# Moving the sample branch's sparse-attention transposes and new-token product into the latent phase's tail, with new PSUM bank assignments and a revised row-weighting schedule in the prompt phase

A Trainium2 kernel in raw Bass, reviewed for correctness before it was run.

## The reference

~~~python
import math
import jax, jax.numpy as jnp
from jax import lax
import numpy as np
D_MODEL = 1024
BATCH = 1
SEQ = 512
DEPTH = 1
DEC_BATCH = 8
DEC_SEQ = 8
PAST_LEN = 4096
PAGE_SIZE = 128
N_META = 16
MLA_HEADS = 8
MLA_NOPE = 64
MLA_ROPE = 32
MLA_V = 64
MLA_KV_LORA = 256
MLA_Q_LORA = 768
MLA_SCALE = (MLA_NOPE + MLA_ROPE) ** -0.5
DSA_HEADS = 8
DSA_HEAD_DIM = 64
DSA_SCALE = DSA_HEAD_DIM ** -0.5
IDX_HEADS = 8
IDX_DIM = 64
TOPK_MAX = 256
D_FF = 2816
CONV_W = 3
ROPE_THETA = 10000.0
EPS = 1e-6
Q_BLOCK = 128
NEG_INF = -1e30
MIX_SIZES = (MLA_Q_LORA, MLA_KV_LORA, MLA_ROPE,
             DSA_HEADS * DSA_HEAD_DIM, DSA_HEADS * DSA_HEAD_DIM, DSA_HEADS * DSA_HEAD_DIM,
             IDX_HEADS * IDX_DIM, IDX_DIM, IDX_HEADS, D_MODEL, D_MODEL)
D_IN = (MLA_Q_LORA + MLA_KV_LORA + MLA_ROPE + 3 * DSA_HEADS * DSA_HEAD_DIM
        + IDX_HEADS * IDX_DIM + IDX_DIM + IDX_HEADS + 2 * D_MODEL)
kernel_name = 'mla_dsa_gated_hybrid_step'
def rms_norm(x, g):
    xf = x.astype(jnp.float32)
    y = xf * lax.rsqrt(jnp.mean(xf * xf, axis=-1, keepdims=True) + EPS)
    return (y * g.astype(jnp.float32)).astype(x.dtype)
def rope(x, pos):
    half = x.shape[-1] // 2
    inv_freq = 1.0 / (ROPE_THETA ** (jnp.arange(half, dtype=jnp.float32) / half))
    ang = pos.astype(jnp.float32)[:, None] * inv_freq[None, :]
    cos = jnp.cos(ang)[:, None, :]
    sin = jnp.sin(ang)[:, None, :]
    xf = x.astype(jnp.float32)
    x1, x2 = xf[..., :half], xf[..., half:]
    return jnp.concatenate([x1 * cos - x2 * sin, x2 * cos + x1 * sin], axis=-1).astype(x.dtype)
def project_mixers(h, pos, lw):
    B, L, _ = h.shape
    z = jnp.einsum('bld,de->ble', h, lw['w_in'])
    cuts = [int(c) for c in np.cumsum(MIX_SIZES)[:-1]]
    c_q, c_kv, k_pe, q_b, k_b, v_b, q_i, k_i, w_i, gate_a, gate_b = jnp.split(z, cuts, axis=-1)
    q = jnp.einsum('blc,chd->blhd', rms_norm(c_q, lw['g_q']), lw['w_uq'])
    q_lat = jnp.einsum('blhn,chn->blhc', q[..., :MLA_NOPE], lw['w_uk'])
    q_pe = rope(q[..., MLA_NOPE:], pos)
    c_kv = rms_norm(c_kv, lw['g_kv'])
    k_pe = rope(k_pe[:, :, None, :], pos)[:, :, 0]
    q_b = rope(q_b.reshape(B, L, DSA_HEADS, DSA_HEAD_DIM), pos)
    k_b = rope(k_b.reshape(B, L, DSA_HEADS, DSA_HEAD_DIM), pos)
    v_b = v_b.reshape(B, L, DSA_HEADS, DSA_HEAD_DIM)
    q_i = rope(q_i.reshape(B, L, IDX_HEADS, IDX_DIM), pos)
    k_i = rope(k_i[:, :, None, :], pos)[:, :, 0]
    w_i = w_i * (IDX_HEADS ** -0.5)
    return (q_lat, q_pe, q_b, q_i, w_i), (c_kv, k_pe, k_b, v_b, k_i), (gate_a, gate_b)
def mla_attend(q_lat, q_pe, q_pos, c_kv, k_pe, w_uv):
    s = jnp.einsum('bqhc,bkc->bhqk', q_lat, c_kv) + jnp.einsum('bqhr,bkr->bhqk', q_pe, k_pe)
    s = s.astype(jnp.float32) * MLA_SCALE
    k_pos = jnp.arange(c_kv.shape[1])
    s = jnp.where(k_pos[None, None, None, :] <= q_pos[None, None, :, None], s, NEG_INF)
    p = jax.nn.softmax(s, axis=-1).astype(c_kv.dtype)
    o_lat = jnp.einsum('bhqk,bkc->bqhc', p, c_kv)
    o = jnp.einsum('bqhc,chv->bqhv', o_lat, w_uv)
    return o.reshape(o.shape[0], o.shape[1], MLA_HEADS * MLA_V)
def indexer_topk(q_i, w_i, q_pos, k_i, topk):
    s = jnp.einsum('bqhd,bkd->bqhk', q_i, k_i).astype(jnp.float32) * (IDX_DIM ** -0.5)
    score = jnp.einsum('bqhk,bqh->bqk', jax.nn.relu(s), w_i.astype(jnp.float32))
    k_pos = jnp.arange(k_i.shape[1])
    score = jnp.where(k_pos[None, None, :] <= q_pos[None, :, None], score, NEG_INF)
    _, idx = lax.top_k(score, topk)
    return idx
def dsa_attend(q, q_pos, k_sel, v_sel, idx):
    s = jnp.einsum('bqhd,bqshd->bhqs', q, k_sel).astype(jnp.float32) * DSA_SCALE
    valid = idx <= q_pos[None, :, None]
    s = jnp.where(valid[:, None], s, NEG_INF)
    p = jax.nn.softmax(s, axis=-1).astype(v_sel.dtype)
    o = jnp.einsum('bhqs,bqshd->bqhd', p, v_sel)
    return o.reshape(o.shape[0], o.shape[1], DSA_HEADS * DSA_HEAD_DIM)
def gather_rows(rows, idx):
    return jax.vmap(lambda rb, ib: rb[ib])(rows, idx)
def gather_selected(pool, page_table, new_rows, idx, past_len):
    B = idx.shape[0]
    in_past = idx < past_len
    ip = jnp.minimum(idx, past_len - 1)
    phys = jnp.take_along_axis(page_table, (ip // PAGE_SIZE).reshape(B, -1), axis=1).reshape(idx.shape)
    from_pool = pool[phys, ip % PAGE_SIZE]
    inew = jnp.clip(idx - past_len, 0, new_rows.shape[1] - 1)
    from_new = gather_rows(new_rows, inew)
    return jnp.where(in_past[..., None, None], from_pool, from_new)
def merge_branches(x, mla_o, dsa_o, gate_a, gate_b, lw):
    o = (jax.nn.sigmoid(gate_a) * jnp.einsum('blv,vd->bld', mla_o, lw['w_br_a'])
         + jax.nn.sigmoid(gate_b) * jnp.einsum('blv,vd->bld', dsa_o, lw['w_br_b']))
    return x + jnp.einsum('bld,de->ble', o, lw['w_o'])
def conv_ffn(h, conv_state, lw):
    L = h.shape[1]
    g = jnp.einsum('bld,df->blf', h, lw['w_ffn_g'])
    u = jnp.einsum('bld,df->blf', h, lw['w_ffn_u'])
    gp = jnp.concatenate([conv_state.astype(g.dtype), g], axis=1)
    gc = lw['ffn_conv_b'] + lw['ffn_conv_w'][0] * gp[:, 0:L]
    for j in range(1, CONV_W):
        gc = gc + lw['ffn_conv_w'][j] * gp[:, j:j + L]
    out = jnp.einsum('blf,fd->bld', jax.nn.silu(gc) * u, lw['w_ffn_d'])
    return out, gp[:, L:]
def prompt_layer(x, lw):
    B, L, _ = x.shape
    pos = jnp.arange(L)
    h = rms_norm(x, lw['norm1_g'])
    (q_lat, q_pe, q_b, q_i, w_i), (c_kv, k_pe, k_b, v_b, k_i), (gate_a, gate_b) = project_mixers(h, pos, lw)
    topk = min(TOPK_MAX, L // 4)
    nb = -(-L // Q_BLOCK)
    lpad = nb * Q_BLOCK
    def to_blocks(a):
        a = jnp.pad(a, [(0, 0), (0, lpad - L)] + [(0, 0)] * (a.ndim - 2))
        return jnp.moveaxis(a.reshape((B, nb, Q_BLOCK) + a.shape[2:]), 1, 0)
    def from_blocks(a):
        return jnp.moveaxis(a, 0, 1).reshape(B, lpad, a.shape[-1])[:, :L]
    def block(args):
        ql, qp, qb, qi, wi, qpos = args
        mla_o = mla_attend(ql, qp, qpos, c_kv, k_pe, lw['w_uv'])
        idx = indexer_topk(qi, wi, qpos, k_i, topk)
        dsa_o = dsa_attend(qb, qpos, gather_rows(k_b, idx), gather_rows(v_b, idx), idx)
        return mla_o, dsa_o
    q_pos_blocks = jnp.arange(lpad).reshape(nb, Q_BLOCK)
    mla_o, dsa_o = lax.map(block, (to_blocks(q_lat), to_blocks(q_pe), to_blocks(q_b),
                                   to_blocks(q_i), to_blocks(w_i), q_pos_blocks))
    x = merge_branches(x, from_blocks(mla_o), from_blocks(dsa_o), gate_a, gate_b, lw)
    zero_state = jnp.zeros((B, CONV_W - 1, D_FF), x.dtype)
    f, conv_new = conv_ffn(rms_norm(x, lw['norm2_g']), zero_state, lw)
    x = x + f
    return x, (c_kv, k_pe, k_b, v_b, k_i, conv_new)
def sample_layer(x, pool_ckv, pool_kpe, pool_k, pool_v, pool_ik, conv_state, page_table, lw):
    B, T, _ = x.shape
    past_len = page_table.shape[1] * PAGE_SIZE
    pos = past_len + jnp.arange(T)
    h = rms_norm(x, lw['norm1_g'])
    (q_lat, q_pe, q_b, q_i, w_i), (c_kv, k_pe, k_b, v_b, k_i), (gate_a, gate_b) = project_mixers(h, pos, lw)
    def paged_rows(pool):
        g = pool[page_table]
        return g.reshape((B, past_len) + pool.shape[2:])
    ckv_all = jnp.concatenate([paged_rows(pool_ckv).astype(c_kv.dtype), c_kv], axis=1)
    kpe_all = jnp.concatenate([paged_rows(pool_kpe).astype(k_pe.dtype), k_pe], axis=1)
    ik_all = jnp.concatenate([paged_rows(pool_ik).astype(k_i.dtype), k_i], axis=1)
    mla_o = mla_attend(q_lat, q_pe, pos, ckv_all, kpe_all, lw['w_uv'])
    topk = min(TOPK_MAX, (past_len + T) // 4)
    idx = indexer_topk(q_i, w_i, pos, ik_all, topk)
    k_sel = gather_selected(pool_k.astype(k_b.dtype), page_table, k_b, idx, past_len)
    v_sel = gather_selected(pool_v.astype(v_b.dtype), page_table, v_b, idx, past_len)
    dsa_o = dsa_attend(q_b, pos, k_sel, v_sel, idx)
    x = merge_branches(x, mla_o, dsa_o, gate_a, gate_b, lw)
    f, conv_new = conv_ffn(rms_norm(x, lw['norm2_g']), conv_state, lw)
    x = x + f
    return x, (c_kv, k_pe, k_b, v_b, k_i, conv_new)
def setup_inputs(seed: int = 0) -> dict:
    key = jax.random.key(seed)
    ks = jax.random.split(key, 32)
    n_pages = PAST_LEN // PAGE_SIZE
    n_used = DEC_BATCH * n_pages
    n_pool = n_used + n_used // 4
    nrm = jax.random.normal
    f32 = jnp.float32
    page_table = jax.random.permutation(ks[0], n_pool)[:n_used].reshape(DEC_BATCH, n_pages).astype(jnp.int32)
    return {
        'x_prompt': nrm(ks[1], (BATCH, SEQ, D_MODEL), f32),
        'x_sample': nrm(ks[2], (DEC_BATCH, DEC_SEQ, D_MODEL), f32),
        'cache_mla_ckv': nrm(ks[3], (DEPTH, n_pool, PAGE_SIZE, MLA_KV_LORA), f32),
        'cache_mla_kpe': nrm(ks[4], (DEPTH, n_pool, PAGE_SIZE, MLA_ROPE), f32),
        'cache_dsa_k': nrm(ks[5], (DEPTH, n_pool, PAGE_SIZE, DSA_HEADS, DSA_HEAD_DIM), f32),
        'cache_dsa_v': nrm(ks[6], (DEPTH, n_pool, PAGE_SIZE, DSA_HEADS, DSA_HEAD_DIM), f32),
        'cache_idx_k': nrm(ks[7], (DEPTH, n_pool, PAGE_SIZE, IDX_DIM), f32),
        'state_ffn_conv': nrm(ks[8], (DEPTH, DEC_BATCH, CONV_W - 1, D_FF), f32),
        'page_table': page_table,
        'meta_tokens': nrm(ks[9], (N_META, D_MODEL), f32),
        'norm1_g': 1.0 + 0.02 * nrm(ks[10], (DEPTH, D_MODEL), f32),
        'w_in': nrm(ks[11], (DEPTH, D_MODEL, D_IN), f32) * D_MODEL ** -0.5,
        'g_q': 1.0 + 0.02 * nrm(ks[12], (DEPTH, MLA_Q_LORA), f32),
        'g_kv': 1.0 + 0.02 * nrm(ks[13], (DEPTH, MLA_KV_LORA), f32),
        'w_uq': nrm(ks[14], (DEPTH, MLA_Q_LORA, MLA_HEADS, MLA_NOPE + MLA_ROPE), f32) * MLA_Q_LORA ** -0.5,
        'w_uk': nrm(ks[15], (DEPTH, MLA_KV_LORA, MLA_HEADS, MLA_NOPE), f32) * MLA_KV_LORA ** -0.5,
        'w_uv': nrm(ks[16], (DEPTH, MLA_KV_LORA, MLA_HEADS, MLA_V), f32) * MLA_KV_LORA ** -0.5,
        'w_br_a': nrm(ks[17], (DEPTH, MLA_HEADS * MLA_V, D_MODEL), f32) * (MLA_HEADS * MLA_V) ** -0.5,
        'w_br_b': nrm(ks[18], (DEPTH, DSA_HEADS * DSA_HEAD_DIM, D_MODEL), f32) * (DSA_HEADS * DSA_HEAD_DIM) ** -0.5,
        'w_o': nrm(ks[19], (DEPTH, D_MODEL, D_MODEL), f32) * D_MODEL ** -0.5,
        'norm2_g': 1.0 + 0.02 * nrm(ks[20], (DEPTH, D_MODEL), f32),
        'w_ffn_g': nrm(ks[21], (DEPTH, D_MODEL, D_FF), f32) * D_MODEL ** -0.5,
        'w_ffn_u': nrm(ks[22], (DEPTH, D_MODEL, D_FF), f32) * D_MODEL ** -0.5,
        'ffn_conv_w': nrm(ks[23], (DEPTH, CONV_W, D_FF), f32) * CONV_W ** -0.5,
        'ffn_conv_b': 0.02 * nrm(ks[24], (DEPTH, D_FF), f32),
        'w_ffn_d': nrm(ks[25], (DEPTH, D_FF, D_MODEL), f32) * D_FF ** -0.5,
        'final_g': 1.0 + 0.02 * nrm(ks[26], (D_MODEL,), f32),
    }
def reference(x_prompt, x_sample, cache_mla_ckv, cache_mla_kpe, cache_dsa_k, cache_dsa_v, cache_idx_k,
              state_ffn_conv, page_table, meta_tokens, norm1_g, w_in, g_q, g_kv, w_uq, w_uk, w_uv,
              w_br_a, w_br_b, w_o, norm2_g, w_ffn_g, w_ffn_u, ffn_conv_w, ffn_conv_b, w_ffn_d, final_g):
    B = x_prompt.shape[0]
    meta = jnp.broadcast_to(meta_tokens[None].astype(x_prompt.dtype), (B, N_META, x_prompt.shape[-1]))
    xp = jnp.concatenate([meta, x_prompt], axis=1)
    xs = x_sample
    new_p = []
    new_s = []
    for l in range(DEPTH):
        lw = {'norm1_g': norm1_g[l], 'w_in': w_in[l], 'g_q': g_q[l], 'g_kv': g_kv[l], 'w_uq': w_uq[l],
              'w_uk': w_uk[l], 'w_uv': w_uv[l], 'w_br_a': w_br_a[l], 'w_br_b': w_br_b[l], 'w_o': w_o[l],
              'norm2_g': norm2_g[l], 'w_ffn_g': w_ffn_g[l], 'w_ffn_u': w_ffn_u[l],
              'ffn_conv_w': ffn_conv_w[l], 'ffn_conv_b': ffn_conv_b[l], 'w_ffn_d': w_ffn_d[l]}
        xp, rows_p = prompt_layer(xp, lw)
        xs, rows_s = sample_layer(xs, cache_mla_ckv[l], cache_mla_kpe[l], cache_dsa_k[l], cache_dsa_v[l],
                                  cache_idx_k[l], state_ffn_conv[l], page_table, lw)
        new_p.append(rows_p)
        new_s.append(rows_s)
    y_prompt = rms_norm(xp, final_g)[:, N_META:]
    y_sample = rms_norm(xs, final_g)
    new_ckv_p = jnp.stack([r[0] for r in new_p], axis=0)
    new_kpe_p = jnp.stack([r[1] for r in new_p], axis=0)
    new_k_p = jnp.stack([r[2] for r in new_p], axis=0)
    new_v_p = jnp.stack([r[3] for r in new_p], axis=0)
    new_ik_p = jnp.stack([r[4] for r in new_p], axis=0)
    new_conv_p = jnp.stack([r[5] for r in new_p], axis=0)
    new_ckv_s = jnp.stack([r[0] for r in new_s], axis=0)
    new_kpe_s = jnp.stack([r[1] for r in new_s], axis=0)
    new_k_s = jnp.stack([r[2] for r in new_s], axis=0)
    new_v_s = jnp.stack([r[3] for r in new_s], axis=0)
    new_ik_s = jnp.stack([r[4] for r in new_s], axis=0)
    new_conv_s = jnp.stack([r[5] for r in new_s], axis=0)
    return (y_prompt, y_sample, new_ckv_p, new_kpe_p, new_k_p, new_v_p, new_ik_p, new_conv_p,
            new_ckv_s, new_kpe_s, new_k_s, new_v_s, new_ik_s, new_conv_s)
_drawn_inputs = setup_inputs
def setup_inputs(seed=0):
    import zlib
    import numpy as np
    out = dict(_drawn_inputs(seed))
    spreads = {}
    factors = {'cache_mla_ckv': 3.596,
     'cache_mla_kpe': 6.594,
     'norm1_g': 2.888,
     'g_q': 8.0,
     'g_kv': 2.684,
     'norm2_g': 2.9,
     'ffn_conv_b': 5.522,
     'final_g': 2.787}
    for name, (base, spread) in spreads.items():
        noise = np.random.default_rng([zlib.crc32(name.encode()), seed]).standard_normal(out[name].shape)
        drawn = base * np.exp(spread * noise) if base else spread * noise
        out[name] = __import__('jax').numpy.asarray(drawn.astype(out[name].dtype))
    for name, factor in factors.items():
        out[name] = (out[name] * factor).astype(out[name].dtype)
    return out
~~~

## The kernel before

This version passed the check below.

Parts that the change does not touch are left out, as marked.

~~~python
from contextlib import ExitStack
import numpy as np
import concourse.bass as bass
import concourse.mybir as mybir
F32 = mybir.dt.float32
I32 = mybir.dt.int32
U32 = mybir.dt.uint32
ACT = mybir.ActivationFunctionType
ALU = mybir.AluOpType
AX = mybir.AxisListType
D = 1024
KD = D // 128
NP = 528
NM = 16
NB = 8
NT = 8
NS = NB * NT
H = 8
PAST = 4096
PAGE = 128
NPG = PAST // PAGE
QL, KVL, PE_, HD = 768, 256, 32, 64
FF = 2816
NF = FF // 128
EPS = 1e-6
NEG = -1e30
TAKEN = -3e38
DUMMY = 3e38
MLA_SCALE = 96.0 ** -0.5
DSA_SCALE = 64.0 ** -0.5
TOPK_P = 132
TOPK_S = 256
NTILE = 5
TW = [128, 128, 128, 128, 80]
NCOL = 592
LAST = 576
UP_A = 376
UP_B = NCOL - UP_A
C_CQ, C_CKV, C_KPE, C_QB, C_KB, C_VB, C_QI, C_KI, C_WI, C_GA, C_GB = (
    0, 768, 1024, 1056, 1568, 2080, 2592, 3104, 3168, 3176, 4200)
SHARED = {name: sem for sem, names in {
# ... lines 42 to 55 left out
class Signals:
# ... lines 57 to 60 left out
    def sem(self, signal):
        name = SHARED.get(signal, signal)
        if name not in self.sems:
            self.sems[name] = self.ctx.enter_context(self.nc.semaphore(name))
# ... lines 65 to 98 left out
def trunk(nc, I, O, scratch, events):
    ctx = ExitStack()
    with ctx:
        S = Signals(nc, ctx, events)
        sem, tick, upto, same, last = S.sem, S.tick, S.upto, S.same, S.last
        mem = ctx.enter_context(nc.sbuf_tensor("mem", [128, 53200], F32))
        PS = ctx.enter_context(nc.psum_tensor("PS", [128, 8, 512], F32))
        K = Region(mem, 0, 31000)
# ... lines 107 to 138 left out
        A = Region(mem, K.at, 53200)
# ... lines 140 to 150 left out
        T = Region(mem, 53200 - TOPK_S - 64, 53200)
# ... lines 152 to 154 left out
        HALF = PAST // 2
        ROW = HALF + NT
        pick_scores = mem[:, picks_at:picks_at + ROW]
        assert picks_at + ROW <= 53200 - TOPK_S - 64 and picks_at == A.at
        P = Region(mem, K.at, 53200 - TOPK_S - 64)
# ... lines 160 to 194 left out
        C = Region(mem, K.at, rows_at)
# ... lines 196 to 212 left out
        R = Region(mem, picks_at, picks_at + ROW)
# ... lines 214 to 220 left out
        G = Region(mem, heads_at, 53200)
# ... lines 222 to 376 left out
        def act_unit(act, u):
# ... lines 378 to 412 left out
            elif kind == "vb":
                r = slice(0, TW[m])
                act.copy(vb[r, m, :], PS[r, b[0], :]).then_inc(sem("unit_act"), tick("unit_act", *u))
            elif kind == "gt":
                if m >= 2:
# ... lines 418 to 615 left out
        AHEAD = 2
        ROWS_B = 0
        K_FROM = 1
# ... lines 619 to 647 left out
        def gates_done(eng):
            for i in range(2):
                eng.wait_ge(sem(f"gates_stored{i}"), upto(f"gates_stored{i}", len(gate_tiles) - 2 + i))
        def phase_a_done(eng):
            eng.wait_ge(sem("product"), upto("product", "gt", len(gate_tiles) - 1))
            eng.wait_ge(sem("unit_act"), upto("unit_act", "gt", len(gate_tiles) - 1))
            eng.wait_ge(sem("b_roped"), upto("b_roped", "kb", 4))
            eng.wait_ge(sem("turned_act"), upto("turned_act", "kb", 4, 0))
# ... lines 656 to 680 left out
        LO, HI = slice(0, 64), slice(64, 128)
# ... lines 682 to 841 left out
        def sp_gates(sp):
            for b in range(NB):
                sp.dma_start(pages_q[8 * b:8 * b + 8, :], I["page_table"][b].partition_broadcast(8)).then_inc(
                    sem("tables_in"), tick("tables_in", by=16))
            for i, (j, ft) in enumerate(gate_tiles):
                sp.wait_ge(sem("unit_act"), upto("unit_act", "gt", i))
                sp.dma_start(scratch["gates"][:, j, ft, :], gate_out[:, i % 2, :]).then_inc(
# ... lines 849 to 851 left out
                if i == 1:
                    sp.wait_ge(sem("picks_done"), upto("picks_done"))
                    sp.dma_start(picked_up[0:NS], picked[NS:128]).then_inc(sem("upper_in"), tick("upper_in", by=16))
                    sp.dma_start(picked_at_up[0:NS], picked_at[NS:128]).then_inc(
# ... lines 856 to 863 left out
        def sp_sample(sp):
# ... lines 865 to 882 left out
            sp.wait_ge(sem("latents_used"), upto("latents_used", 4 * (NB - 1) + 3))
            sp.dma_start(vb[:, 0:4, :], O["new_v_p"][0, 0, 0:512].rearrange("(m p) h d -> p m (h d)", p=128)
                         ).then_inc(sem("vb_back"), tick("vb_back", by=16))
        def pe_latent(pe):
# ... lines 887 to 897 left out
            def dots(b):
# ... lines 899 to 904 left out
                for k in range(4):
# ... lines 906 to 909 left out
                    if b == 0 and k == 0:
                        wait_unit_read(pe, ("gt", len(gate_tiles) - 1))
                    if k >= 2:
                        pe.wait_ge(sem("scored"), upto("scored", b, k - 2))
# ... lines 914 to 939 left out
            def rotary(b, k, phase):
                for q in range(2):
                    for u in range(2):
                        for half, r in enumerate((LO, HI)):
                            c, i = k - 1 + (half + phase) % 2, 2 * half + q
                            ins = pe.matmul(PS[64 * u:64 * u + 64, c % 2, 128 * i:128 * i + 128], qpe_z[r, b % 2, i, :],
# ... lines 946 to 956 left out
            def outputs(b):
# ... lines 958 to 960 left out
                for u in range(2):
                    ins = pe.matmul(PS[64 * u:64 * u + 64, 3, 0:2], ident[:, 64 - 64 * u:128 - 64 * u],
                                    col[:, b % 2, 0:2], start=True, stop=True)
                ins.then_inc(sem("swapped"), tick("swapped", b))
# ... lines 965 to 985 left out
            def close(b):
                pe.wait_ge(sem("fold_ready"), upto("fold_ready"))
                pe.wait_ge(sem("o_rows_out"), upto("o_rows_out", b))
                pe_sturn(pe, ("o", b), [o_rows[:, 128 * f:128 * f + 128] for f in range(2)], 64, right=fold)
            for b in range(NB):
                dots(b)
            close(NB - 2)
            pe.wait_ge(sem("neg_max"), upto("neg_max", NB - 1))
            for h in range(H):
                par = slice(64 * (h % 2), 64 * (h % 2) + 64)
                at = 256 + 64 * (h // 2)
                ins = pe.matmul(PS[0:NS, h % 2, at:at + 64], qbT[par, h // 2, 512:512 + NS],
                                kbT[par, h // 2, 512:512 + NS], start=True, stop=True)
            ins.then_inc(sem("new_dots"), tick("new_dots"))
            outputs(NB - 1)
            close(NB - 1)
            pe.wait_ge(sem("sturn_out"), upto("sturn_out", ("o", NB - 1)))
            for h in range(H):
                for f in range(2):
                    ins = pe.matmul(PS[64 * (h % 2):64 * (h % 2) + 64, 0, 64 * (h // 2):64 * (h // 2) + 64],
                                    wuv[:, f, 64 * h:64 * h + 64],
                                    o_lat[:, f, :].rearrange("p (b h t) -> p b h t", b=NB, h=H)[:, :, h, :],
                                    start=f == 0, stop=f == 1)
            ins.then_inc(sem("o_s_done"), tick("o_s_done", 0))
        def act_latent(act):
            phase_a_done(act)
            act.wait_ge(sem("own_masks"), upto("own_masks"))
            wait_stored(act, "vb")
            act.wait_ge(sem("stored_vb_s"), upto("stored_vb_s", 4))
            def exp(b):
                row = row_scores[b % 2]
                act.wait_ge(sem("neg_max"), upto("neg_max", b))
                act.activation(row, row, ACT.Exp, bias=col[:, b % 2, 0:1], accum_out=col[:, b % 2, 1:2]).then_inc(
                    sem("exped"), tick("exped", b))
            def turn_out(b, k):
# ... lines 1021 to 1068 left out
                act.wait_ge(sem("o_lat_done"), upto("o_lat_done", b))
                act.wait_ge(sem("sum_inverse"), upto("sum_inverse", b))
                act.activation(o_rows, PS[:, 2, 0:KVL], ACT.Copy, scale=col[:, b % 2, 10:11]).then_inc(
                    sem("o_rows_out"), tick("o_rows_out", b))
            def turn_rows(b):
                act_sturn(act, ("o", b), o_lat[:, :, 64 * b:64 * b + 64],
                          PS[:, sturn_bank(("o", b)), 0:128].rearrange("p (a n) -> p a n", a=2))
            for b in range(NB):
                dots(b)
            turn_rows(NB - 2)
            exp(NB - 1)
            outputs(NB - 1)
            act.wait_ge(sem("sel_shifted"), upto("sel_shifted"))
            act.activation(s_sel, s_sel, ACT.Exp).then_inc(sem("sel_exped"), tick("sel_exped"))
            scale_rows(NB - 1)
            turn_rows(NB - 1)
            act.wait_ge(sem("o_s_done"), upto("o_s_done", 0))
            act.copy(oT_s, PS[:, 0, 0:256].rearrange("p (a n) -> p a n", a=4)).then_inc(
                sem("o_s_out"), tick("o_s_out", 0))
        PICKS = 3 * TOPK_S // 8
        picks_before = {"cq": 4, "uq": 3, "qb": 2, "kb": 2}
        pick_plan = {(k, m): n for k, n in picks_before.items() for m in range(NTILE)}
        pick_plan["qb", 0] = 16
        pick_plan["gt", 0] = PICKS - sum(pick_plan.values())
        def pick(dve, link, step):
            r, k = divmod(step, 3)
            top = picked_at[:, 8 * r:8 * r + 8]
            if k == 0:
                link(dve.max(top, pick_scores))
            elif k == 1:
                dve.max_index(picked[:, 8 * r:8 * r + 8], top, pick_scores)
            else:
                link(dve.match_replace(pick_scores, top, pick_scores, TAKEN))
                same(("picks_done",), ("chain_dve",))
        FINDS = NPG + 3 + NT
        def find_rows(dve, link, i):
# ... lines 1105 to 1189 left out
        def dve_own_start(dve, link):
            dve.memset(wi_last, 0.0).then_inc(sem("wi_zeroed"), tick("wi_zeroed"))
            wait_stored(dve, "ki")
            dve.wait_ge(sem("stored_ki_s"), upto("stored_ki_s", 4))
            dve.tensor_tensor(fold4[:, 0:32], ident[:, 0:32], ident[:, 32:64], ALU.add)
            link(dve.tensor_tensor(fold4[:, 32:64], ident[:, 64:96], ident[:, 96:128], ALU.add))
            link(dve.tensor_tensor(fold4[:, 0:32], fold4[:, 0:32], fold4[:, 32:64], ALU.add))
            link(dve.tensor_copy(fold4[:, 32:64], fold4[:, 0:32]))
# ... lines 1198 to 1246 left out
        def dve_latent(dve, link):
            phase_a_done(dve)
            dve.memset(flat3(qpe_z), 0.0).then_inc(sem("zeroed"), tick("zeroed"))
            dve.tensor_tensor(fold, ident[:, 0:64], ident[:, 64:128], ALU.add).then_inc(
                sem("fold_ready"), tick("fold_ready"))
            def top(b):
# ... lines 1253 to 1298 left out
            score_chosen(dve, link)
            top(NB - 1)
            divide(NB - 1)
            share_chosen(dve, link)
        KEYS = [128, 256, 384, 512, NP]
        heads_of = lambda x: [x] if x[1] == 4 else [(x[0], x[1], 2 * x[2]), (x[0], x[1], 2 * x[2] + 1)]
        pair_of = lambda g: g if g[1] == 4 else (g[0], g[1], g[2] // 2)
        tile = lambda kind, m, n=range(4): [(kind, m, i) for i in n]
        quads = range(2)
        pairs_p = (tile("a", 4, quads) + tile("a", 0) + tile("a", 1) + tile("a", 2) + tile("a", 3) +
                   tile("b", 4, quads) + tile("b", 0) + tile("b", 1) + tile("b", 2) + tile("b", 3))
        pair_no = {x: n for n, x in enumerate(pairs_p)}
        slot_p = {g: 2 * (pair_no[x] % 2) + j for x in pairs_p for j, g in enumerate(heads_of(x))}
        stat_p = {g: stat[:, 2 * (pair_no[x] % 3) + j, :] for x in pairs_p for j, g in enumerate(heads_of(x))}
        pick_at = {n: (2, n - 4, 6) for n in range(4, 10)} | {n: (3, n - 14, 8) for n in range(14, 22)}
        v_cost = [{("b", 2): 2, ("b", 3): 0}.get(x[0:2], 7) for x in pairs_p]
        late = pair_no["b", 0, 0]
        parts = [(ft, c) for ft in range(KD) for c in range(2)]
        parts_at = {late + n: parts[n:n + 1] for n in range(16)}
        part_cols = [slice(0, UP_A), slice(UP_A, NCOL)]
        v_upto = [NS * sum(v_cost[:n + 1]) // sum(v_cost) for n in range(len(pairs_p))]
        v_step = {q: next(n for n in range(len(pairs_p)) if v_upto[n] > q) for q in range(NS)}
        index_at = {n: [("i", 2, n)] for n in range(4)} | {n: [("i", 3, n - 10)] for n in range(10, 14)}
        pe_order = []
        for n, x in enumerate(pairs_p + [None] * 2):
            if x:
                pe_order.append(("quad" if x[1] == 4 else "score", x))
                if n in parts_at:
                    pe_order.append(("part", parts_at[n][0]))
                pe_order += [("v", (q,)) for q in range(NS) if v_step[q] == n]
            if n >= 2:
                pe_order.append(("weigh", pairs_p[n - 2]))
            for i in index_at.get(n, []):
                pe_order.append(("score", i))
            if 1 <= n < len(pairs_p) + 1:
                pe_order += [("turn", g) for g in heads_of(pairs_p[n - 1])]
        groups_p = [g for what, x in pe_order if what in ("quad", "score") for g in heads_of(x)]
        banks_p, bank_before, singles = {}, {}, 0
        for n, g in enumerate(groups_p):
            if g[1] == 4:
                banks_p[g] = [6, 7]
            else:
                ring = (0, 7) if g[0] == "b" and pair_no[pair_of(g)] >= late else (0, 6, 7)
                banks_p[g] = [ring[singles % len(ring)]]
                singles += 1
            bank_before[g] = [e for e in (next((e for e in groups_p[:n][::-1] if b in banks_p[e]), None)
                                          for b in banks_p[g]) if e]
        pturns = [t for what, g in pe_order if what == "turn" for t in ([("P", g), ("Q", g)] if g[1] == 4 else [("P", g)])]
        last_turn = lambda x: ("Q", x) if x[1] == 4 else ("P", heads_of(x)[1])
        pturn_no = {t: i + 1 for i, t in enumerate(pturns)}
        def q_cols(m):
            return slice(128 * m, 128 * m + 128) if m < 4 else slice(LAST, LAST + 16)
        def scores_at(g):
            b = banks_p[g]
            return PS[:, b[0], :] if len(b) == 1 else PS[:, b[0]:b[0] + 2, :].rearrange("p a b -> p (a b)")
        def group_read(eng, g):
            name = "relu_p_done" if g[0] == "i" else "masked"
            eng.wait_ge(sem(name), upto(name, g))
        def phase_c_done(eng):
            eng.wait_ge(sem("o_s_done"), upto("o_s_done", 0))
            eng.wait_ge(sem("o_s_out"), upto("o_s_out", 0))
            eng.wait_ge(sem("picks_done"), upto("picks_done"))
        def pe_prompt(pe):
            phase_c_done(pe)
            def score(x):
                kind, m, i = x
                if kind == "i":
                    pe.wait_ge(sem("qi_back"), upto("qi_back"))
                elif kind == "a":
                    pe.wait_ge(sem("heads_back"), upto("heads_back"))
                for g in heads_of(x):
                    for e in bank_before[g]:
                        group_read(pe, e)
                for g in heads_of(x):
                    h = g[2]
                    par = slice(64 * (h % 2), 64 * (h % 2) + 64)
                    if kind == "i":
                        q, keys = qiT[par, h // 2, q_cols(m)], kiT[par, 0:KEYS[m]]
                    elif kind == "b":
                        q, keys = qbT[par, h // 2, q_cols(m)], kbT[par, h // 2, 0:KEYS[m]]
                    else:
                        q, keys = qT[0:96, h, q_cols(m)], kT[0:96, h, 0:KEYS[m]]
                    pe.matmul(scores_at(g)[:, 0:KEYS[m]], q, keys, start=True, stop=True).then_inc(
                        sem("scored_p"), tick("scored_p", g))
# ... lines 1383 to 1404 left out
            def turn(t, srcs):
# ... lines 1406 to 1410 left out
                for src in srcs:
                    k, w = src.shape
                    ins = pe.transpose(bank[0:w, at:at + k], src, ident[0:k, 0:k])
                    at += k
                ins.then_inc(sem("pturned"), tick("pturned", t))
# ... lines 1416 to 1422 left out
            def weigh(x):
# ... lines 1424 to 1426 left out
                if n >= 4:
                    pe.wait_ge(sem("o_out"), upto("o_out", pairs_p[n - 4]))
                v = vm if kind == "a" else vb
                if kind == "b":
                    pe.wait_ge(sem("vb_back"), upto("vb_back"))
# ... lines 1432 to 1446 left out
                for k in range(m + 1):
                    for j, g in enumerate(heads_of(x)):
                        h = g[2]
                        ins = pe.matmul(PS[64 * j:64 * j + 64, 2, 128 * (n % 4):128 * (n % 4) + 128],
# ... lines 1451 to 1454 left out
            def turn_v(g):
# ... lines 1456 to 1458 left out
                for p in range(4):
                    ins = pe.transpose(PS[:, 3, 128 * p:128 * p + 128], v_sums[:, 128 * p:128 * p + 128], ident)
                ins.then_inc(sem("v_turned"), tick("v_turned", g))
            def weigh_rows(x):
# ... lines 1463 to 1475 left out
            def part(x):
                ft, c = x
                pe.wait_ge(sem("branch_w_in0"), upto("branch_w_in0"))
                if x == parts[0]:
                    group_read(pe, [g for g in groups_p if 6 in banks_p[g]][-1])
                    pe.wait_ge(sem("o_out"), upto("o_out", ("a", 3, H // 2 - 1)))
                else:
                    before = parts[parts.index(x) - 1]
                    pe.wait_ge(sem("mixed"), upto("mixed", before[0], 0, before[1]))
                w = branch_w[ft // 4][0][:, :, 128 * (ft % 4):128 * (ft % 4) + 128]
                cols = part_cols[c]
                for k in range(4):
                    ins = pe.matmul(PS[:, 6, 0:cols.stop - cols.start], w[:, k, :], oT_a[:, k, cols],
                                    start=k == 0, stop=k == 3)
                ins.then_inc(sem("branch_dots"), tick("branch_dots", ft, 0, c))
            pe_sparse(pe)
            for kind, g in pe_order:
                {"part": part, "quad": quad, "score": score, "turn": turn_probs, "weigh": weigh, "v": weigh_rows}[kind](g)
            turn_v(NS // 4 - 1)
        def act_prompt(act):
            phase_c_done(act)
            act.copy(oT_a[:, :, 512:512 + NS], oT_s)
            act_sparse(act)
            def relu(g):
                kind, m, h = g
                act.wait_ge(sem("scored_p"), upto("scored_p", g))
                if h >= 2 or m == 3:
                    act.wait_ge(sem("acc_done"), upto("acc_done", ("i", m, h - 2) if h >= 2 else ("i", 2, 6 + h)))
                act.activation(relu_p[:, h % 2, 0:KEYS[m]], scores_at(g)[:, 0:KEYS[m]], ACT.Relu, scale=0.125).then_inc(
                    sem("relu_p_done"), tick("relu_p_done", g))
            def exp(g):
                act.wait_ge(sem("masked"), upto("masked", g))
                p, st = probs[:, slot_p[g], 0:KEYS[g[1]]], stat_p[g]
                act.activation(p, p, ACT.Exp, bias=st[:, 0:1], scale=-1.0, accum_out=st[:, 2:3]).then_inc(
                    sem("exped_p"), tick("exped_p", g))
            def norm(g):
                act.wait_ge(sem("inverted_p"), upto("inverted_p", g))
                p = probs[:, slot_p[g], 0:KEYS[g[1]]]
                act.activation(p, p, ACT.Copy, scale=stat_p[g][:, 3:4]).then_inc(
                    sem("normed_a"), tick("normed_a", g))
            def out(g):
# ... lines 1517 to 1520 left out
                if n >= 2:
                    act.wait_ge(sem("o_done"), upto("o_done", pairs_p[n - 2]))
                keys = min(KEYS[m], 512)
                act.copy(probs_T[:, slot_p[g], 0:keys], PS[:, 4 + pturn_no[t] % 2, 0:keys]).then_inc(
# ... lines 1525 to 1544 left out
            def rows_out(g):
# ... lines 1546 to 1550 left out
                ins.then_inc(sem("o_b_out"), tick("o_b_out", g))
            for n, x in enumerate(pairs_p + [None] * 2):
                if x:
                    for g in heads_of(x):
                        exp(g)
                    for q in [q for q in range(3, NS, 4) if v_step[q] == n]:
                        act.wait_ge(sem("v_used"), upto("v_used", q))
                        if q > 4:
                            rows_out(q // 4 - 1)
                        act.copy(v_sums, PS[:, 1, :]).then_inc(sem("v_sums_out"), tick("v_sums_out", q // 4))
                if n >= 2:
                    output_out(pairs_p[n - 2])
                for i in index_at.get(n, []):
                    for g in heads_of(i):
                        relu(g)
                if 1 <= n < len(pairs_p) + 1:
                    for g in heads_of(pairs_p[n - 1]):
                        out(g)
                if x and x[0] == "a":
# ... lines 1570 to 1572 left out
        def dve_prompt(dve, link):
            phase_c_done(dve)
            link(dve.memset(causal_last[:, 0:512], 0.0))
            for c in range(4):
# ... lines 1577 to 1597 left out
            def mask_scores(g):
# ... lines 1599 to 1609 left out
                if n >= 2:
                    dve.wait_ge(sem("pturned"), upto("pturned", last_turn(pairs_p[n - 2])))
                dve.tensor_tensor_reduce(probs[:, slot_p[g], 0:keys], scores_at(g)[:, 0:keys], mask, scale, -NEG,
                                                ALU.add, ALU.min, stat_p[g][:, 0:1]).then_inc(
# ... lines 1614 to 1636 left out
            def mix_part(x):
# ... lines 1638 to 1643 left out
                dve.tensor_tensor(o_mixT[:, ft, cols], gates[:, i % 4, cols], PS[:, 6, 0:cols.stop - cols.start],
                                  ALU.mult).then_inc(sem("mixed"), tick("mixed", ft, 0, c))
            for n, x in enumerate(pairs_p):
                for g in heads_of(x):
                    mask_scores(g)
                if n in pick_at:
                    m, i, steps = pick_at[n]
                    pick(m, 2 * i, 2 * steps)
                for i in index_at.get(n, []):
                    for g in heads_of(i):
                        sum_index(g)
# ... lines 1655 to 1658 left out
                if n in pick_at:
                    m, i, steps = pick_at[n]
                    pick(m, 2 * i + 1, 2 * steps)
            dve.wait_ge(sem("o_new_out"), upto("o_new_out"))
            dve.wait_ge(sem("o_b_out"), upto("o_b_out", NS // 4 - 1))
            for par in range(2):
                r = slice(64 * par, 64 * par + 64)
                o = oT_b[r, :, 512:512 + NS]
                ins = dve.tensor_tensor(o, o, prod[r, 0:512].rearrange("p (a b q) -> p b a q", a=4, b=2)[:, par], ALU.add)
            ins.then_inc(sem("o_b_ready"), tick("o_b_ready"))
        def score_rows(dve, q):
# ... lines 1670 to 1676 left out
            dve.tensor_reduce(dots_k[:, :, 2 * q:2 * q + 2].rearrange("p h t -> p t h"),
                              rows[:, q % 5, :].rearrange("p (t h d) -> p t h d", t=2, h=H), AX.X, ALU.add).then_inc(
                sem("k_scored"), tick("k_scored", q))
        def sp_prompt(sp):
            phase_c_done(sp)
            wait_stored(sp, "vb")
            sp.dma_start(vb_last[0:16], O["new_v_p"][0, 0, 512:528].rearrange("l h d -> l (h d)")).then_inc(
                sem("vb_last_in"), tick("vb_last_in", by=16))
        gather_times = [(5 * (n // 2 - 1) + 3 + n % 2 if n >= 4 else 0.5, n, None) for n in range(2, 2 * NB)]
        gather_times += [(0 if q < 2 else max(1, K_FROM + (q - 4) * (5 * NB - K_FROM) / NS), q, q) for q in range(NS)]
        gather_order = [x[1:] for x in sorted(gather_times, key=lambda x: (x[0], x[1]))]
        def gp_gather(gp, name, q):
            pool_rows = I[f"cache_dsa_{name}"].rearrange("l n p h d -> (l n p) (h d)")
            if name == "k" and q == 0:
                gp.wait_ge(sem("k_rows_found"), upto("k_rows_found"))
            if name == "v" and q == 0:
                gp.wait_ge(sem("sturn_out"), upto("sturn_out", ("n", ROWS_B)))
            if q >= 5 or name == "v":
                used = "k_scored" if name == "k" or q < 5 else "v_used"
                gp.wait_ge(sem(used), upto(used, q - 5 if q >= 5 else max(x for x in range(NS) if x % 5 == q)))
            for f in range(2):
                gp.indirect_dma_start(rows[:, q % 5, 512 * f:512 * f + 512], None, pool_rows,
                                      bass.IndirectOffsetOnAxis(ap=kq_no[:, 2 * q + f:2 * q + f + 1] if name == "k" else
                                                                row_no[:, f, q:q + 1], axis=0)).then_inc(
                    sem(f"rows_in{q % 5}"), tick(f"rows_in{q % 5}", *((name, q) if f else ()), by=16))
        def pe_sparse(pe):
            pe.wait_ge(sem("sel_probs"), upto("sel_probs"))
            for b in range(2):
                for h in range(4 * b, 4 * b + 4):
                    ins = pe.transpose(PS[:, b, 128 * (h % 4):128 * (h % 4) + 128], s_sel[:, h, 0:128], ident)
                ins.then_inc(sem("sel_turned"), tick("sel_turned", b))
            for h in range(H):
                ins = pe.transpose(PS[0:NS, 2, 64 * h:64 * h + 64], s_sel[0:NS, h, 128:128 + NS], ident[0:NS, 0:NS])
            ins.then_inc(sem("sel_turned"), tick("sel_turned", 2))
            for f in range(3):
                pe.wait_ge(sem("sel_out"), upto("sel_out", f))
            for h in range(H):
                p = h // 2
                ins = pe.matmul(PS[:, 7, 64 * h:64 * h + 64], vb[0:NS, 4, 128 * p:128 * p + 128], p_new[0:NS, h, :],
                                start=True, stop=True)
            ins.then_inc(sem("o_new_done"), tick("o_new_done"))
            pe.wait_ge(sem("o_new_out"), upto("o_new_out"))
        def act_sparse(act):
            for b in range(2):
                act.wait_ge(sem("sel_turned"), upto("sel_turned", b))
                src = PS[:, b, :].rearrange("p (h f q) -> p h f q", h=4, f=2)
                for f in range(2):
                    ins = act.copy(p_sel[:, f, :, 4 * b:4 * b + 4].rearrange("p q h -> p h q"), src[:, :, f, :])
                ins.then_inc(sem("sel_out"), tick("sel_out", b))
            act.wait_ge(sem("sel_turned"), upto("sel_turned", 2))
            act.copy(p_new[0:NS], PS[0:NS, 2, :].rearrange("p (h q) -> p h q", h=H)).then_inc(
                sem("sel_out"), tick("sel_out", 2))
            act.wait_ge(sem("o_new_done"), upto("o_new_done"))
            act.wait_ge(sem("k_scored"), upto("k_scored", NS - 1))
            act.copy(prod[:, 0:512], PS[:, 7, :]).then_inc(sem("o_new_out"), tick("o_new_out"))
        def join_halves(dve, link, v, op):
            lo, hi, other = slice(0, NS), slice(NS, 128), small[:, 40:48]
            link(dve.tensor_copy(other[lo], v[hi]))
            link(dve.tensor_tensor(v[lo], v[lo], other[lo], op))
            link(dve.tensor_copy(v[hi], v[lo]))
        def wide_chosen(v):
            return v.unsqueeze(2).to_broadcast([128, H, 128 + NS])
        def score_chosen(dve, link):
            lo, hi = slice(0, NS), slice(NS, 128)
            dve.memset(s_sel[hi, :, 128:128 + NS], NEG)
            link(dve.scalar_tensor_tensor(out=s_sel[:, :, 0:128], in0=dots_k, scalar=DSA_SCALE,
                                          in1=slot_bias[:, 0:128].unsqueeze(1).to_broadcast([128, H, 128]),
                                          op0=ALU.mult, op1=ALU.add))
            dve.wait_ge(sem("new_dots"), upto("new_dots"))
            bias = new_bias[lo].rearrange("p a b -> p (a b)").unsqueeze(1).to_broadcast([NS, 4, NS])
            for par in range(2):
                ins = dve.scalar_tensor_tensor(out=s_sel[lo, par:H:2, 128:128 + NS],
                                               in0=PS[lo, par, 256:512].rearrange("p (h k) -> p h k", h=4),
                                               scalar=DSA_SCALE, in1=bias, op0=ALU.mult, op1=ALU.add)
            link(ins)
            link(dve.tensor_reduce(head_max, s_sel, AX.X, ALU.max))
            join_halves(dve, link, head_max, ALU.max)
            dve.tensor_tensor(s_sel, s_sel, wide_chosen(head_max), ALU.subtract).then_inc(
                sem("sel_shifted"), tick("sel_shifted"))
        def share_chosen(dve, link):
            dve.wait_ge(sem("sel_exped"), upto("sel_exped"))
            link(dve.tensor_reduce(head_sum, s_sel, AX.X, ALU.add))
            join_halves(dve, link, head_sum, ALU.add)
            link(dve.reciprocal(head_sum, head_sum))
            dve.tensor_tensor(s_sel, s_sel, wide_chosen(head_sum), ALU.mult).then_inc(
                sem("sel_probs"), tick("sel_probs"))
        mix_units = [(ft, j) for j in range(2) for ft in range(KD)]
        mix_no = {x: i for i, x in enumerate(mix_units)}
        branch_w = [[b.rearrange("p (k n) -> p k n", k=4) for b in half] for half in branch_w]
        w_out = mem[:, rows_at:rows_at + 8192].rearrange("p (n k c) -> p n k c", n=2, k=KD)
        up_pieces = [(kind, p) for p in range(NF // 2) for kind in ("g", "u")]
        down_pieces = [(n, p) for n in range(2) for p in range(6)]
        pieces = [("up", x) for x in up_pieces] + [("down", x) for x in down_pieces]
        piece_no = {x: i for i, x in enumerate(pieces)}
        def piece_slot(x):
            return w_slots[:, piece_no[x] % 6, :]
# ... lines 1773 to 1778 left out
        def load_back(sp, u):
# ... lines 1780 to 1784 left out
            else:
                sp.wait_ge(sem("o_new_done"), upto("o_new_done"))
            sp.dma_start(gates[:, i % 4, :], scratch["gates"][:, j, ft, :]).then_inc(
                sem(f"gates_in{i % 4}"), tick(f"gates_in{i % 4}", u, by=16))
        def sp_merge(sp):
# ... lines 1790 to 1799 left out
            sp.wait_ge(sem("o_b_ready"), upto("o_b_ready"))
            sp.wait_ge(sem("o_out"), upto("o_out", pairs_p[-1]))
            for n in range(2):
                sp.dma_start(w_out[:, n], I["w_o"][0].rearrange("(k p) n -> p k n", p=128)
# ... lines 1804 to 1819 left out
            sp.dma_start(conv_state[0:16], I["state_ffn_conv"][0].rearrange("b j f -> (b j) f")).then_inc(
                sem("conv_in"), tick("conv_in", by=16))
            for i, x in enumerate(pieces):
                if 4 <= i < 6:
                    sp.wait_ge(sem("out_dots"), upto("out_dots", (1, 4)))
# ... lines 1825 to 1858 left out
        def pe_merge(pe):
            for g in groups_p[-3:]:
                group_read(pe, g)
            for t in pturns[-2:]:
                pe.wait_ge(sem("pturn_out"), upto("pturn_out", t))
            pe.wait_ge(sem("o_out"), upto("o_out", pairs_p[-1]))
            pe.wait_ge(sem("o_b_ready"), upto("o_b_ready"))
            pe.wait_ge(sem("branch_w_in1"), upto("branch_w_in1"))
# ... lines 1867 to 1878 left out
            def h2_turn(m):
                pe.wait_ge(sem("x_normed"), upto("x_normed", m))
                for j in range(2):
                    if 2 <= m < 4:
                        pe.wait_ge(sem("h2_ready"), upto("h2_ready", ("h2", m - 2, j)))
                    for k in range(4):
                        ins = pe.transpose(PS[:, h2_bank(m) + j, 128 * k:128 * k + TW[m]],
                                           x_norm[0:TW[m], m % 2, 512 * j + 128 * k:512 * j + 128 * k + 128],
                                           ident[0:TW[m], 0:TW[m]])
                    ins.then_inc(sem("h2_turned"), tick("h2_turned", m, j))
            for m in range(NTILE):
# ... lines 1890 to 1914 left out
        def pe_ffn(pe):
            pe.transpose(PS[:, 6, 0:88], conv_rows[0:88], ident[0:88, 0:88]).then_inc(
                sem("conv_w_turned"), tick("conv_w_turned"))
            pe.wait_ge(sem("h2_ready"), upto("h2_ready", ("h2", 4, 1)))
            pe.wait_ge(sem("conv_w_out"), upto("conv_w_out"))
            def last_rows(f):
                pe.wait_ge(sem("last_two_ready"), upto("last_two_ready", f))
                if f:
                    pe.wait_ge(sem("conv_turned_out"), upto("conv_turned_out", f - 1))
                pe.transpose(PS[0:18, 7, 0:128], last_two[:, f % 2, :], ident).then_inc(
                    sem("conv_turned"), tick("conv_turned", f))
            for f in range(NF):
# ... lines 1927 to 1929 left out
                if f:
                    pe.wait_ge(sem("state_out"), upto("state_out", f - 1))
                pe.transpose(PS[:, 6, 0:16], conv_state[0:16, 128 * f:128 * f + 128], ident[0:16, 0:16]).then_inc(
                    sem("state_turned"), tick("state_turned", f))
                for j in range(2):
# ... lines 1935 to 2138 left out
        def _(sp):
            sp.dma_start(ident, I["c_ident"]).then_inc(sem("ident_in"), tick("ident_in", by=16))
            load_x(sp, 0)
            sp.dma_start(g1c, I["norm1_g"].rearrange("a (k p) -> p (a k)", p=128),
# ... lines 2143 to 2359 left out
_OUTS = {
# ... lines 2361 to 2365 left out
_SCRATCH = {"q_b": (NS, 512), "gates": (128, 2, KD, NCOL), "qT": (96, H * NCOL), "kT": (96, H * NP),
            "vm": (128, 5 * 512), "qi": (128, 5 * NCOL)}
def constants():
# ... lines 2369 to 2373 left out
    out = {"c_ident": np.eye(128, dtype=np.float32),
           "c_same_t": np.tile(np.eye(8), (8, 1)).astype(np.float32),
           "c_causal8": np.tile(np.where(np.tri(8) > 0, 0.0, NEG), (8, 1)).astype(np.float32),
# ... lines 2377 to 2388 left out
_INS = ["x_prompt", "x_sample", "cache_mla_ckv", "cache_mla_kpe", "cache_dsa_k", "cache_dsa_v", "cache_idx_k",
        "state_ffn_conv", "page_table", "meta_tokens", "norm1_g", "w_in", "g_q", "g_kv", "w_uq", "w_uk", "w_uv",
        "w_br_a", "w_br_b", "w_o", "norm2_g", "w_ffn_g", "w_ffn_u", "ffn_conv_w", "ffn_conv_b", "w_ffn_d", "final_g"]
def build(nc, arrays, events):
    I = {n: nc.dram_tensor("in_" + n, a.shape, mybir.dt.from_np(a.dtype), kind="ExternalInput").ap()
         for n, a in arrays.items()}
    O = {n: nc.dram_tensor("out_" + n, s, F32, kind="ExternalOutput").ap() for n, s in _OUTS.items()}
    scratch = {n: nc.dram_tensor("tmp_" + n, s, F32).ap() for n, s in _SCRATCH.items()}
# ... lines 2397 to 2408 left out
~~~

## The change

The PE and ScalarE work on the chosen-key probabilities used to run at the start of the prompt phase, behind a full phase barrier. The change splits it and slots the transposes and the new-token product around the last latent output, so they fill waits there. The sparse new-token result moves to bank 0, the latent output to bank 2 and the third transpose group to bank 3, which lets the first prompt quads start in banks 6 and 7 without waiting for the old phase to drain. Value-row weighting is also spread evenly over the first 32 prompt pairs.

~~~diff
--- before.py
+++ after.py
@@ -997,13 +997,15 @@
                 ins = pe.matmul(PS[0:NS, h % 2, at:at + 64], qbT[par, h // 2, 512:512 + NS],
                                 kbT[par, h // 2, 512:512 + NS], start=True, stop=True)
             ins.then_inc(sem("new_dots"), tick("new_dots"))
             outputs(NB - 1)
+            pe_sparse_turns(pe)
             close(NB - 1)
+            pe_sparse_new(pe)
             pe.wait_ge(sem("sturn_out"), upto("sturn_out", ("o", NB - 1)))
             for h in range(H):
                 for f in range(2):
-                    ins = pe.matmul(PS[64 * (h % 2):64 * (h % 2) + 64, 0, 64 * (h // 2):64 * (h // 2) + 64],
+                    ins = pe.matmul(PS[64 * (h % 2):64 * (h % 2) + 64, 2, 64 * (h // 2):64 * (h // 2) + 64],
                                     wuv[:, f, 64 * h:64 * h + 64],
                                     o_lat[:, f, :].rearrange("p (b h t) -> p b h t", b=NB, h=H)[:, :, h, :],
                                     start=f == 0, stop=f == 1)
             ins.then_inc(sem("o_s_done"), tick("o_s_done", 0))
@@ -1080,11 +1082,12 @@
             outputs(NB - 1)
             act.wait_ge(sem("sel_shifted"), upto("sel_shifted"))
             act.activation(s_sel, s_sel, ACT.Exp).then_inc(sem("sel_exped"), tick("sel_exped"))
             scale_rows(NB - 1)
+            act_sparse(act)
             turn_rows(NB - 1)
             act.wait_ge(sem("o_s_done"), upto("o_s_done", 0))
-            act.copy(oT_s, PS[:, 0, 0:256].rearrange("p (a n) -> p a n", a=4)).then_inc(
+            act.copy(oT_s, PS[:, 2, 0:256].rearrange("p (a n) -> p a n", a=4)).then_inc(
                 sem("o_s_out"), tick("o_s_out", 0))
         PICKS = 3 * TOPK_S // 8
         picks_before = {"cq": 4, "uq": 3, "qb": 2, "kb": 2}
         pick_plan = {(k, m): n for k, n in picks_before.items() for m in range(NTILE)}
@@ -1310,9 +1313,9 @@
         pair_no = {x: n for n, x in enumerate(pairs_p)}
         slot_p = {g: 2 * (pair_no[x] % 2) + j for x in pairs_p for j, g in enumerate(heads_of(x))}
         stat_p = {g: stat[:, 2 * (pair_no[x] % 3) + j, :] for x in pairs_p for j, g in enumerate(heads_of(x))}
         pick_at = {n: (2, n - 4, 6) for n in range(4, 10)} | {n: (3, n - 14, 8) for n in range(14, 22)}
-        v_cost = [{("b", 2): 2, ("b", 3): 0}.get(x[0:2], 7) for x in pairs_p]
+        v_cost = [{("b", 3): 0}.get(x[0:2], 7) for x in pairs_p]
         late = pair_no["b", 0, 0]
         parts = [(ft, c) for ft in range(KD) for c in range(2)]
         parts_at = {late + n: parts[n:n + 1] for n in range(16)}
         part_cols = [slice(0, UP_A), slice(UP_A, NCOL)]
@@ -1324,15 +1327,19 @@
             if x:
                 pe_order.append(("quad" if x[1] == 4 else "score", x))
                 if n in parts_at:
                     pe_order.append(("part", parts_at[n][0]))
-                pe_order += [("v", (q,)) for q in range(NS) if v_step[q] == n]
+                rows_n = [q for q in range(NS) if v_step[q] == n]
+                first = next((i + 1 for i, q in enumerate(rows_n) if q % 4 == 3), len(rows_n))
+                pe_order += [("v", (q,)) for q in rows_n[:first]]
             if n >= 2:
                 pe_order.append(("weigh", pairs_p[n - 2]))
             for i in index_at.get(n, []):
                 pe_order.append(("score", i))
             if 1 <= n < len(pairs_p) + 1:
                 pe_order += [("turn", g) for g in heads_of(pairs_p[n - 1])]
+            if x:
+                pe_order += [("v", (q,)) for q in rows_n[first:]]
         groups_p = [g for what, x in pe_order if what in ("quad", "score") for g in heads_of(x)]
         banks_p, bank_before, singles = {}, {}, 0
         for n, g in enumerate(groups_p):
             if g[1] == 4:
@@ -1358,13 +1365,14 @@
             eng.wait_ge(sem("o_s_done"), upto("o_s_done", 0))
             eng.wait_ge(sem("o_s_out"), upto("o_s_out", 0))
             eng.wait_ge(sem("picks_done"), upto("picks_done"))
         def pe_prompt(pe):
-            phase_c_done(pe)
+            pe.wait_ge(sem("picks_done"), upto("picks_done"))
             def score(x):
                 kind, m, i = x
                 if kind == "i":
                     pe.wait_ge(sem("qi_back"), upto("qi_back"))
+                    pe.wait_ge(sem("o_new_out"), upto("o_new_out"))
                 elif kind == "a":
                     pe.wait_ge(sem("heads_back"), upto("heads_back"))
                 for g in heads_of(x):
                     for e in bank_before[g]:
@@ -1487,16 +1495,17 @@
                 for k in range(4):
                     ins = pe.matmul(PS[:, 6, 0:cols.stop - cols.start], w[:, k, :], oT_a[:, k, cols],
                                     start=k == 0, stop=k == 3)
                 ins.then_inc(sem("branch_dots"), tick("branch_dots", ft, 0, c))
-            pe_sparse(pe)
             for kind, g in pe_order:
                 {"part": part, "quad": quad, "score": score, "turn": turn_probs, "weigh": weigh, "v": weigh_rows}[kind](g)
             turn_v(NS // 4 - 1)
         def act_prompt(act):
             phase_c_done(act)
+            act.wait_ge(sem("o_new_done"), upto("o_new_done"))
+            act.wait_ge(sem("k_scored"), upto("k_scored", NS - 1))
+            act.copy(prod[:, 0:512], PS[:, 0, :]).then_inc(sem("o_new_out"), tick("o_new_out"))
             act.copy(oT_a[:, :, 512:512 + NS], oT_s)
-            act_sparse(act)
             def relu(g):
                 kind, m, h = g
                 act.wait_ge(sem("scored_p"), upto("scored_p", g))
                 if h >= 2 or m == 3:
@@ -1698,38 +1707,35 @@
                 gp.indirect_dma_start(rows[:, q % 5, 512 * f:512 * f + 512], None, pool_rows,
                                       bass.IndirectOffsetOnAxis(ap=kq_no[:, 2 * q + f:2 * q + f + 1] if name == "k" else
                                                                 row_no[:, f, q:q + 1], axis=0)).then_inc(
                     sem(f"rows_in{q % 5}"), tick(f"rows_in{q % 5}", *((name, q) if f else ()), by=16))
-        def pe_sparse(pe):
+        def pe_sparse_turns(pe):
             pe.wait_ge(sem("sel_probs"), upto("sel_probs"))
             for b in range(2):
                 for h in range(4 * b, 4 * b + 4):
                     ins = pe.transpose(PS[:, b, 128 * (h % 4):128 * (h % 4) + 128], s_sel[:, h, 0:128], ident)
                 ins.then_inc(sem("sel_turned"), tick("sel_turned", b))
             for h in range(H):
-                ins = pe.transpose(PS[0:NS, 2, 64 * h:64 * h + 64], s_sel[0:NS, h, 128:128 + NS], ident[0:NS, 0:NS])
+                ins = pe.transpose(PS[0:NS, 3, 64 * h:64 * h + 64], s_sel[0:NS, h, 128:128 + NS], ident[0:NS, 0:NS])
             ins.then_inc(sem("sel_turned"), tick("sel_turned", 2))
+        def pe_sparse_new(pe):
             for f in range(3):
                 pe.wait_ge(sem("sel_out"), upto("sel_out", f))
             for h in range(H):
                 p = h // 2
-                ins = pe.matmul(PS[:, 7, 64 * h:64 * h + 64], vb[0:NS, 4, 128 * p:128 * p + 128], p_new[0:NS, h, :],
+                ins = pe.matmul(PS[:, 0, 64 * h:64 * h + 64], vb[0:NS, 4, 128 * p:128 * p + 128], p_new[0:NS, h, :],
                                 start=True, stop=True)
             ins.then_inc(sem("o_new_done"), tick("o_new_done"))
-            pe.wait_ge(sem("o_new_out"), upto("o_new_out"))
         def act_sparse(act):
             for b in range(2):
                 act.wait_ge(sem("sel_turned"), upto("sel_turned", b))
                 src = PS[:, b, :].rearrange("p (h f q) -> p h f q", h=4, f=2)
                 for f in range(2):
                     ins = act.copy(p_sel[:, f, :, 4 * b:4 * b + 4].rearrange("p q h -> p h q"), src[:, :, f, :])
                 ins.then_inc(sem("sel_out"), tick("sel_out", b))
             act.wait_ge(sem("sel_turned"), upto("sel_turned", 2))
-            act.copy(p_new[0:NS], PS[0:NS, 2, :].rearrange("p (h q) -> p h q", h=H)).then_inc(
+            act.copy(p_new[0:NS], PS[0:NS, 3, :].rearrange("p (h q) -> p h q", h=H)).then_inc(
                 sem("sel_out"), tick("sel_out", 2))
-            act.wait_ge(sem("o_new_done"), upto("o_new_done"))
-            act.wait_ge(sem("k_scored"), upto("k_scored", NS - 1))
-            act.copy(prod[:, 0:512], PS[:, 7, :]).then_inc(sem("o_new_out"), tick("o_new_out"))
         def join_halves(dve, link, v, op):
             lo, hi, other = slice(0, NS), slice(NS, 128), small[:, 40:48]
             link(dve.tensor_copy(other[lo], v[hi]))
             link(dve.tensor_tensor(v[lo], v[lo], other[lo], op))
~~~

## The check

The check is the build for the chip, then a run in the instruction-level simulator with its race detector on. The run must end, and the outputs must be finite and agree with the reference within bounds. The ways it can end:

A. it passes
B. a data race: two accesses to the same memory (SBUF, PSUM or DRAM) that nothing orders, a PSUM bank conflict among them
C. a semaphore race: a wait that different increments can meet, or an increment or clear that is not ordered with a wait and can change what the wait sees
D. deadlock or hang: instructions wait on each other for ever, whether the build finds the cycle, the simulator stops, or the run times out
E. NaN or inf turns up in an output or on the way
F. wrong values: finite, but they differ from the reference by more than the check allows
G. a read of memory that was never written or still holds another tile's data, or an access out of bounds
H. the build refuses the kernel: no space, an operand or instruction that the hardware rules do not allow, or a check of the builder such as low-precision accumulation
I. the chip stops the program with an error

## The review, before the run

**Bank 0.**
- `new_dots` is read by VectorE in `score_chosen`, which runs before `share_chosen` signals `sel_probs`. `pe_sparse_turns` waits on that signal before transposing into banks 0 and 1.
- ScalarE reads the transposes in `act_sparse`. `pe_sparse_new` waits for all three `sel_out` events before overwriting bank 0.
- `act_prompt` then reads bank 0 into `prod`. Walking `pe_order`, the quad at n=0 uses banks 6 and 7. The first single-bank group is head 0 of `("i", 2, 0)`, which takes ring entry 0. That is where `pe.wait_ge(sem("o_new_out"), ...)` was added. Safe.

**Bank 1.** The next writer is `weigh_rows`. PE has already waited for `sel_out` 1. Safe.

**Bank 2.**
- The last latent output is read by `scale_rows(NB - 1)`. `close(NB - 1)` waits for `o_rows_out` before the new `o_s` matmuls write there.
- PE no longer waits for `o_s_out`, so the first `weigh` needs another edge. It depends on transposed probabilities, which depend on VectorE masking and ScalarE exp. Both engines still run `phase_c_done`, which includes `o_s_out`. Ordered transitively.

**Bank 3.** `swapped` for the last batch feeds the sum inverse, computed before `share_chosen`, so `sel_probs` covers that read. `turn_v` later writes bank 3 after PE has waited for `sel_out` 2. Safe.

**Banks 6 and 7.** PE waits for `sturn_out` of `("o", NB - 1)` before `o_s`, so an early quad does not overtake that reader if the small transposes live there. `sturn_bank` is not shown. A value of 0, 1 or 3 would collide with `act_sparse`, because `close(NB - 1)` writes before PE waits on `sel_out`. Full-width scores in banks 0 and 1, and `swapped` at columns 0:2 of bank 3, make those values unlikely.

**Deadlock.**
- PE runs outputs, sparse turns, close, sparse new, `o_s`.
- ScalarE runs outputs, exp of `s_sel`, `scale_rows`, `act_sparse`, `turn_rows`, the `o_s` copy.
- VectorE runs `score_chosen`, `top`, `divide`, `share_chosen`.
- `sel_probs` needs only `sel_exped`. `act_sparse` needs turns that PE issues before `close`. `close` needs `o_rows_out`, which ScalarE issues before `act_sparse`. `o_new_out` needs `o_s_done`, `o_new_done` and `k_scored`, all from earlier work. No cycle.

**Semaphore counts.** `sel_turned` and `sel_out` still tick three times each; `o_new_done`, `o_new_out`, `o_s_done` and `o_s_out` tick once each. The `SHARED` table is hidden. Signals shared on one engine stay in that engine's program order.

**Schedule.** There are 36 pairs and 32 of them cost 7, a total of 224. `v_upto[n]` is exactly 2(n+1), so step n holds rows 2n and 2n+1. A row with q%4==3 is always the second, so `first` is 2 and the deferred list is empty. ScalarE copies `v_sums` on odd steps and PE needs the copy at the next even step, whose dependencies all lie in earlier steps. The last row falls at n=31, before the zero-cost `("b", 3)` pairs.

**SBUF, the least trusted place.** `p_sel` and `p_new` used to be written after `phase_c_done(act)` and are now written while `o_rows`, `o_lat`, `fold` and `wuv` are live. Regions `C` and `P` both start at `K.at`, and the tile lines are hidden. Overlap with `o_rows` or `fold`, which `close(NB - 1)` reads before PE waits on `sel_out`, would be a race. Overlap with row scores would be harmless, since `sel_turned` follows their last readers.

`gates` reloads wait on `o_new_done`, now earlier than `o_s_out`. SP still passes `phase_c_done` in `sp_prompt`, so this is safe provided that runs before `sp_merge`. `vb[0:NS, 4]` is untouched by `vb_back`, which writes tiles 0 to 3.

**Numerics and flags.** Arithmetic is unchanged. The Trainium skill's PSUM page says a starting matmul clears the written bits of its bank and quadrants. Each `o_s` group closes before the next starts in its quadrants, as before.

Chances: A 70%, B 16%, C 3%, D 4%, E 1%, F 3%, G 2%, H 1%, I 0%.

Forecast: A.

## The result

The version passed the check. It also gave the right result on a Trainium2 chip.

## Why

The check and the chip run show that the version holds. They do not show which wait carries each access, so the orderings below come from reading the printed lines. The slips described are not run.

**Bank 2, the latent output.** The last batch's result is read by `act.activation(o_rows, PS[:, 2, 0:KVL], ...)`. In `close(NB - 1)`, PE runs `pe.wait_ge(sem("o_rows_out"), upto("o_rows_out", b))`, and only later issues the `o_s` matmuls that now write bank 2.

The third transpose group could not have stayed in bank 2. `pe_sparse_turns` runs before `close`, guarded only by `sel_probs`. That signal follows `sel_exped`, which ScalarE issues before `scale_rows(NB - 1)`. No printed wait would have ordered a write to bank 2 there after the read. The change puts the group in bank 3.

**Bank 0, the new-token product.** Three tenants follow one another.
- VectorE reads `new_dots` in `score_chosen`, before `share_chosen` signals `sel_probs`.
- PE then writes the transposes. ScalarE copies them out, and `pe.wait_ge(sem("sel_out"), upto("sel_out", f))` for all three counts precedes the product.
- ScalarE reads the product in `act_prompt`.

Had `o_s` stayed in bank 0, its matmuls would have overwritten the product before that copy, which comes after `phase_c_done(act)` and so after `o_s_done`.

**The first prompt user of bank 0.** The step n=0 quad takes banks 6 and 7. The next score is `("i", 2, 0)`, whose first head is single number 0 and gets ring entry 0. The added `pe.wait_ge(sem("o_new_out"), upto("o_new_out"))` for kind `"i"` stands before it. Without that wait the matmul could have overwritten bank 0 before the copy into `prod`.

**Where that wait sits.** The old code held it at the end of `pe_sparse`. Suppose it had stayed at the end of `pe_sparse_new`. On PE the wait would precede the `o_s` matmuls. On ScalarE the copy that signals `o_new_out` comes after `phase_c_done(act)`, which waits for `o_s_done`. PE would then wait for ScalarE's copy while ScalarE waited for PE's later matmuls: a deadlock.

**Dropping `phase_c_done(pe)`.** PE no longer waits for `o_s_out` before reusing bank 2. The first `weigh` is still late enough. VectorE runs `phase_c_done(dve)` before `mask_scores`, ScalarE's `exp` waits for `masked`, and the weights that `weigh` needs come from that chain. The quad itself needs only banks 6 and 7.

**Schedule.** There are 36 pairs and 32 of them cost 7, so `v_upto[n]` is 2(n+1) up to n=31 and each of those steps holds rows 2n and 2n+1. A row with `q % 4 == 3` is always second, so `rows_n[first:]` is empty and the new trailing append changes no order here. PE and ScalarE both use `v_step`, so they stay in agreement.

**Not settled by the print.** The values of `sturn_bank`, the body of `divide`, and the addresses of `p_sel` and `p_new` are not shown. `p_sel` and `p_new` are now written earlier, while `o_rows` and `o_lat` are live. The pass with the race detector on says that no overlap was left unordered in that run, not why.

## On a chip

The Trainium skill's PSUM page says that two engines touching one bank and quadrant at once raise a collision error, and can return wrong data near the edge of the overlap even without the error, so reassigned banks are worth confirming on silicon too, although the check's race detector also looks for bank conflicts. This version did give the right result on a Trainium2 chip. That is the only chip evidence shown, and it gives neither timing nor a count of repeated runs.

## The review in hindsight

The forecast of A was right. The deciding step was following each moved bank from its last reader to its next writer: "`close(NB - 1)` waits for `o_rows_out` before the new `o_s` matmuls write there" for bank 2, and the placement of the `o_new_out` wait before the first user of bank 0. The conclusion of the deadlock walk also held; it listed each engine's own order before comparing them. Its line that `sel_probs` "needs only `sel_exped`" is loose, since VectorE also runs `top(NB - 1)` and `divide(NB - 1)` before `share_chosen`.

Two places were left as likelihoods. The `sturn_bank` paragraph argues from "make those values unlikely" and not from a line. The SBUF paragraph names two tiles it cannot place. Both rest on lines not printed, so the 16% kept for B is a fair reserve.

One gap is real. The review does not say why the third transpose group had to leave bank 2. Stating that `sel_probs` does not order `scale_rows` would have tested the bank assignment more sharply than calling bank 3 safe.

## What to carry to other kernels

When work moves to an earlier phase and a phase barrier is dropped, list each PSUM bank's tenants in order, and for each handover name the wait on the next user's engine or the chain of waits that replaces it. Then check that no moved wait now stands ahead of work on its own engine that the signalling engine needs first. Recompute schedule formulas with real counts: here the new split of rows turned out to be empty.
